# A change to a kernel

A Trainium2 kernel in raw Bass. Each change is traced through the code before it is run; then its result is given, and at the end why.

## The inputs

From the reference program:

~~~python
D_MODEL = 1024
BATCH = 1
SEQ = 1024
DEPTH = 1
DEC_BATCH = 8
DEC_SEQ = 1
PAST_LEN = 2048
PAGE_SIZE = 128
FFN_DIM = 2816
RWKV_HEADS = 8
RWKV_HEAD = 64
RWKV_DIM = RWKV_HEADS * RWKV_HEAD
DECAY_LORA = 64
ICLR_LORA = 64
GATE_LORA = 128
RWKV_PROJ = 3 * RWKV_DIM + DECAY_LORA + ICLR_LORA + GATE_LORA
LNX_EPS = 64e-5
MLA_HEADS = 8
QK_NOPE = 64
QK_ROPE = 32
V_HEAD = 64
Q_LORA = 768
KV_LORA = 256
CACHE_W = KV_LORA + QK_ROPE
MLA_SCALE = (QK_NOPE + QK_ROPE) ** -0.5
ROPE_BASE = 10000.0
Q_BLOCK = 128
MEM_TOKENS = 256
MEM_HEADS = 4
MEM_HEAD_DIM = 128
MEM_DIM = MEM_HEADS * MEM_HEAD_DIM
N_BRANCH = 3
IN_PROJ = RWKV_PROJ + Q_LORA + KV_LORA + QK_ROPE + MEM_DIM + N_BRANCH * D_MODEL
IN_SPLITS = (RWKV_PROJ,
             RWKV_PROJ + Q_LORA,
             RWKV_PROJ + Q_LORA + KV_LORA,
             RWKV_PROJ + Q_LORA + KV_LORA + QK_ROPE,
             RWKV_PROJ + Q_LORA + KV_LORA + QK_ROPE + MEM_DIM)
RMS_EPS = 1e-6
PAGE_POOL_SPARE = 4
~~~

The reference program's inputs, by name, type and shape:

~~~text
x_prompt: float32 [1, 1024, 1024]
x_sample: float32 [8, 1, 1024]
cache_mla: float32 [1, 160, 128, 288]
state_rwkv: float32 [1, 8, 8, 64, 64]
state_shift: float32 [1, 8, 1792]
cache_mem_k: float32 [1, 8, 256, 4, 128]
cache_mem_v: float32 [1, 8, 256, 4, 128]
page_table: int32 [8, 16]
mem_prompt: float32 [1, 256, 1024]
ffn1_pre: float32 [1, 1024]
ffn1_post: float32 [1, 1024]
ffn1_gate: float32 [1, 1024, 2816]
ffn1_up: float32 [1, 1024, 2816]
ffn1_down: float32 [1, 2816, 1024]
mix_pre: float32 [1, 1024]
mix_post: float32 [1, 1024]
w_in: float32 [1, 1024, 6432]
rwkv_mu: float32 [1, 1792]
rwkv_w0: float32 [1, 512]
rwkv_w2: float32 [1, 64, 512]
rwkv_a0: float32 [1, 512]
rwkv_a2: float32 [1, 64, 512]
rwkv_g2: float32 [1, 128, 512]
rwkv_k_k: float32 [1, 512]
rwkv_k_a: float32 [1, 512]
rwkv_r_k: float32 [1, 8, 64]
rwkv_lnx_g: float32 [1, 512]
rwkv_lnx_b: float32 [1, 512]
rwkv_w_o: float32 [1, 512, 1024]
mla_q_norm: float32 [1, 768]
mla_w_qb: float32 [1, 768, 768]
mla_kv_norm: float32 [1, 256]
mla_w_uk: float32 [1, 256, 8, 64]
mla_w_uv: float32 [1, 256, 8, 64]
mla_w_o: float32 [1, 512, 1024]
mem_norm: float32 [1, 1024]
mem_w_k: float32 [1, 1024, 512]
mem_w_v: float32 [1, 1024, 512]
mem_w_o: float32 [1, 512, 1024]
w_out: float32 [1, 1024, 1024]
ffn2_pre: float32 [1, 1024]
ffn2_post: float32 [1, 1024]
ffn2_gate: float32 [1, 1024, 2816]
ffn2_up: float32 [1, 1024, 2816]
ffn2_down: float32 [1, 2816, 1024]
~~~

## The kernel

This version passes the check below. Parts that the changes do not touch are left out, as marked.

~~~python
import numpy as np
import concourse.bass as bass
from concourse import mybir
from contextlib import ExitStack
F32 = mybir.dt.float32
ALU = mybir.AluOpType
ACT = mybir.ActivationFunctionType
AX = mybir.AxisListType
P = 128
D = 1024
DT = D // P
SEQ = 1024
DEC = 8
T = SEQ + DEC
# ... lines 15 to 19 left out
class Count:
    def __init__(self, k, name):
        self.sem = k.nc.alloc_semaphore(name=name)
        k.semaphores.append(self.sem)
        self.n = 0
    def up(self, instruction, by=1):
        instruction.then_inc(self.sem, by)
        self.n += by
        return self.n
# ... lines 29 to 32 left out
        before, k.semaphores = k.semaphores, []
# ... lines 34 to 61 left out
    bank = [k.ps[s][:, :].rearrange("p (f t) -> p f t", f=4) for s in range(4)]
# ... lines 63 to 113 left out
def store_y(k, src):
# ... lines 115 to 120 left out
    bank = [k.ps[s][:, :].rearrange("p (f t) -> p f t", f=4) for s in range(4)]
    copied = Count(k, "y_lhs_copied")
    lhs = k.C[:, 0:2, 0:D].rearrange("p s (f t) -> p s f t", f=DT)
    with nc.Block() as block:
        @block.scalar
        def _(act):
            with act.Fori(0, n_tiles // 2) as pair:
                i = pair * 2
                for s in range(2):
                    act.wait_ge(transposed.sem, 2 * i + 2 * s + 2)
                    nc.scalar.activation(lhs[:, s], src[:, :, bass.ds((i + s) * P, P)], ACT.Copy).then_inc(copied.sem, 1)
# ... lines 132 to 181 left out
class InverseRms:
# ... lines 183 to 187 left out
        self.sums = k.ps[7][:, 0:n // 2 * 16].rearrange("p (i j) -> p j i", j=16)
        self.full = cols // P
        self.factor = k.psum_flat[:, 0:cols]
        self.act_s = Steps(k, name + "_squares", [("sq", f) for f in range(n)] + ["root"])
        self.dve_s = Steps(k, name + "_pairs", [("pair", i) for i in range(n // 2)] + ["sum", "inverse"])
        self.pe_s = Steps(k, name + "_sums", list(range(n // 2)) + ["spread"])
        self.chain = Count(k, name + "_inverse_chain")
    def columns(self, op):
        ins = op(self.k.rms_col[:, 0:self.full], self.sums[:, 0:self.full, :])
# ... lines 197 to 209 left out
    def on_dve(self, dve):
        for i in range(self.n // 2):
            a, b = self.slots[i % 2]
            self.act_s.wait(dve, ("sq", 2 * i + 1))
# ... lines 214 to 217 left out
        ins = self.columns(lambda out, x: self.k.nc.vector.reciprocal(out, out))
# ... lines 219 to 238 left out
def rms_norm(k, name, src, n, gain, dst=None, residual=None, half=1.0, cols=T, to_src=False, fetch=None):
# ... lines 240 to 246 left out
    with nc.Block() as block:
# ... lines 248 to 257 left out
        def add(eng, f):
# ... lines 259 to 281 left out
def project(k, name, x, kt, w_dram, col0, n, out):
# ... lines 283 to 288 left out
    def load(sp, s, i):
        sp.dma_start(w[:, s], src[:, :, bass.ds(col0 + i * P, P)]).then_inc(landed[s].sem, 16)
# ... lines 291 to 325 left out
        self.sem = k.nc.alloc_semaphore(name=name)
        k.semaphores.append(self.sem)
        self.steps, self.per, self.primed, self.at = list(steps), len(steps), primed, 0
# ... lines 329 to 334 left out
    def wait(self, eng, step, it=0, before=0):
        n = self.steps.index(step) + 1 + self.per * (int(self.primed) - before)
        eng.wait_ge(self.sem, it * self.per + n)
RH, RN = 8, 64
RD = RH * RN
RT = RD // P
RPROJ = 3 * RD + 64 + 64 + 128
RPT = RPROJ // P
CH = 64
# ... lines 344 to 357 left out
        self.banks = (6, 7, 0)
# ... lines 359 to 376 left out
def rwkv_vectors(k):
# ... lines 378 to 385 left out
    pe_s = Steps(k, "vec_products", [(m, j) for j in J for m in "za"] + ["sums"] + [("spread", j) for j in J])
    norms = HeadNorms(k)
    act_s = Steps(k, "vec_functions", ["tanh", "gate"] + [(m, j) for j in J for m in "sa"] +
                  ["root"] + [(m, j) for j in J for m in ("up", "down", "prev")])
    dve_s = Steps(k, "vec_elementwise", [(m, j) for j in J for m in ("sq",)] + ["inverse"] +
                  [("kn", j) for j in J] + [(m, j) for j in J for m in ("cum", "scaled")])
# ... lines 392 to 397 left out
    with nc.Block() as block:
# ... lines 399 to 404 left out
        def _(pe):
# ... lines 406 to 421 left out
            for j in J:
                dve_s.wait(pe, ("sq", j))
# ... lines 424 to 431 left out
        def _(act):
            act_s.done(nc.scalar.activation(low[0:64], low[0:64], ACT.Tanh), "tanh")
            act_s.done(nc.scalar.activation(gl, gl, ACT.Sigmoid), "gate")
            for j in J:
                pe_s.wait(act, ("z", j))
                for g in G:
                    ins = nc.scalar.activation(s_[:, j, grp(g)], k.ps[g][:, 0:TG], ACT.Sigmoid,
                                               bias=k.w0[:, j:j + 1])
                act_s.done(ins, ("s", j))
                pe_s.wait(act, ("a", j))
                for g in G:
                    ins = nc.scalar.activation(a_[:, j, grp(g)], k.ps[3 + g][:, 0:TG], ACT.Sigmoid,
                                               bias=k.a0[:, j:j + 1])
                act_s.done(ins, ("a", j))
            pe_s.wait(act, "sums")
# ... lines 447 to 453 left out
        def _(dve):
            def link(ins):
                chain.up(ins)
                dve.wait_ge(chain.sem, chain.n)
# ... lines 458 to 460 left out
                dve_s.done(nc.vector.tensor_tensor(k.A[:, 4 + j], kn[:, j], kn[:, j], ALU.mult), ("sq", j))
# ... lines 462 to 464 left out
            for j in J:
                pe_s.wait(dve, ("spread", j))
                norm = k.A[:, 4 + j]
                at = 512 * 3 * (j % 2)
# ... lines 469 to 491 left out
def rwkv_scan(k):
# ... lines 493 to 506 left out
    X = k.rw
# ... lines 508 to 519 left out
    bank = [[k.ps[4 * s + b][:, :] for b in range(4)] for s in R2]
    def half(b, lo, c):
        return b[:, lo:lo + RT * c].rearrange("p (h c) -> p h c", h=RT)
    pe_s = Steps(k, "scan_products",
                 [(m, s) for s in R2 for m in ("gram", "turned")] +
                 [(m, s, l) for l in LV for m in ("Y", "Z") for s in R2][:-1] +
                 [("W", 0), ("Z", 1, LV[-1]), ("U", 0), ("S", 0), ("W", 1), ("U", 1), ("O", 0), ("S", 1), ("O", 1)],
                 primed=True)
    act_s = Steps(k, "scan_copies",
                  [("turned", s) for s in R2] + [("Y", s, l) for l in LV for s in R2] +
                  [(m, s) for s in R2 for m in "WU"] + [("O", s) for s in R2], primed=True)
    dve_s = Steps(k, "scan_masks_and_sums",
                  [("gram", s) for s in R2] + [("first", s) for s in R2] +
                  [("T", s, l) for l in LV for s in R2] + [("state", s) for s in R2], primed=True)
# ... lines 534 to 538 left out
    with nc.Block() as block:
        @block.gpsimd
        def _(pool):
            nc.gpsimd.memset(ST[0][:, :, :], 0.0).then_inc(zeroed.sem, 1)
            with pool.Fori(0, NCH // 2) as it:
                for s in R2:
                    pe_s.wait(pool, ("O", s), it, before=1)
                    dve_s.wait(pool, ("state", s), it, before=1)
                    at = bass.ds((it * 2 + s) * CH, CH)
# ... lines 548 to 562 left out
        def _(pe):
            pe_s.prime(pe)
            pe.wait_ge(zeroed.sem, 1)
            def settled():
                pe.sem_inc(settled_at.sem, 1)
# ... lines 568 to 688 left out
        def _(dve):
            dve_s.prime(dve)
            with dve.Fori(0, NCH // 2) as it:
# ... lines 692 to 699 left out
                for s in R2:
# ... lines 701 to 703 left out
                    nc.vector.tensor_tensor(Tm[s], Tm[s], k.ident4, ALU.add).then_inc(chain.sem, 1)
# ... lines 705 to 717 left out
                for s in R2:
                    pe_s.wait(dve, ("S", s), it)
# ... lines 720 to 727 left out
def rwkv_sample_step(k):
# ... lines 729 to 731 left out
    W = k.W[:, :, :].rearrange("p s c -> p (s c)")
    S = W[:, 0:2048].rearrange("p (i j) -> p i j", j=RN)
# ... lines 734 to 757 left out
    with nc.Block() as block:
        @block.sync
        def _(sp):
            sp.dma_start(S, state).then_inc(state_landed.sem, 16)
# ... lines 762 to 773 left out
            sp.dma_start(state_out, S).then_inc(stored.sem, 16)
# ... lines 775 to 812 left out
        def _(dve):
            def link(ins):
                chain.up(ins)
                dve.wait_ge(chain.sem, chain.n)
# ... lines 817 to 828 left out
            nc.vector.tensor_tensor(S, S, tmp, ALU.add).then_inc(stepped.sem, 1)
            dve.wait_ge(stepped.sem, 1)
            link(nc.vector.tensor_tensor(tmp, S, over_rows(0), ALU.mult))
            nc.vector.tensor_reduce(o, tmp, AX.X, ALU.add).then_inc(stepped.sem, 1)
@stage
def rwkv_finish(k):
# ... lines 835 to 838 left out
    pe_s = Steps(k, "fin_sums", [x for j in range(RT + 1) for x in
                 ([("mean", j), ("bonus", j)] if j < RT else []) + ([("var", j - 1)] if j else [])] +
                 ["sums"] + [(m, j) for j in J for m in ("spread", "g")])
    act_s = Steps(k, "fin_functions", [("sq", j) for j in J] + ["root"] + [("g", j) for j in J])
    dve_s = Steps(k, "fin_elementwise", [x for j in J for x in [("rk", j), ("centred", j), ("bonus", j)]] + ["inverse"] +
                  [("norm", j) for j in J])
# ... lines 845 to 849 left out
    with nc.Block() as block:
# ... lines 851 to 854 left out
        def _(pe):
            pe.wait_ge(landed.sem, 16)
            for j in range(RT + 1):
# ... lines 858 to 870 left out
                if j:
                    act_s.wait(pe, ("sq", j - 1))
# ... lines 873 to 887 left out
        def _(act):
# ... lines 889 to 891 left out
            pe_s.wait(act, "sums")
            act_s.done(norms.each(lambda c, x: nc.scalar.activation(c, x, ACT.Sqrt, scale=1.0 / RN,
                                                                    bias=k.lnx_eps[0:2 * RT, 0:1])), "root")
# ... lines 895 to 900 left out
        def _(dve):
            def link(ins):
                chain.up(ins)
                dve.wait_ge(chain.sem, chain.n)
# ... lines 905 to 970 left out
def ffn_core(k, name, w_gate, w_up, w_down):
# ... lines 972 to 982 left out
    pe_s = Steps(k, name + "_products", gu_steps + dn_steps, primed=True)
# ... lines 984 to 986 left out
    act_s = Steps(k, name + "_functions", steps_of(("sig", "hi")), primed=True)
    dve_s = Steps(k, name + "_sums", steps_of(("silu", "h", "lo")) + dn_steps, primed=True)
# ... lines 989 to 994 left out
    def load(sp, u, i):
# ... lines 996 to 1000 left out
        for m in range(2):
            sp.dma_start(raw[u][:, m * D:(m + 1) * D].rearrange("p (f c) -> p f c", f=DT),
                         gu_src[m][:, :, bass.ds((i * 2 + t) * P, P)]).then_inc(landed[u].sem, 16)
    with nc.Block() as block:
# ... lines 1005 to 1008 left out
        def _(sp):
# ... lines 1010 to 1013 left out
            def refill(u, it, i):
                dve_s.wait(sp, ("w", u), it)
                sp.sem_inc(k.settled.sem, 1)
# ... lines 1017 to 1133 left out
class SplitWeights:
# ... lines 1135 to 1143 left out
    def loads(self, sp):
        self.load(sp, 0, 0)
        self.load(sp, 1, 1)
        if self.n > 2:
            with sp.Fori(0, self.n // 2 - 1) as it:
                for s in range(2):
                    sp.wait_ge(self.low_made[s].sem, it + 1)
                    sp.sem_inc(self.k.settled.sem, 1)
# ... lines 1152 to 1155 left out
    def low(self, dve, s, m):
        dve.wait_ge(self.high_made[s].sem, m + 1)
        self.k.nc.vector.tensor_tensor(self.parts[s][:, 1, :], self.raw[s], self.parts[s][:, 0, :].bitcast(F32),
                                       ALU.subtract).then_inc(self.low_made[s].sem, 1)
# ... lines 1160 to 1168 left out
        ins = k.nc.tensor.matmul(out, parts[:, a, cols], k.XR[:, b, f, grp(g)],
                                 start=first and n == 0, stop=last and n == 2)
# ... lines 1171 to 1228 left out
def rwkv_project(k):
# ... lines 1230 to 1246 left out
    before = k.sq[:, 1, 0:RPT * DEC].rearrange("p (j b) -> p j b", b=DEC)
# ... lines 1248 to 1250 left out
    with nc.Block() as block:
# ... lines 1252 to 1309 left out
        def _(dve):
# ... lines 1311 to 1318 left out
            def once(it, last):
                for s in range(2):
# ... lines 1321 to 1333 left out
                    nc.vector.tensor_copy(k.mu_now[:, 0:1], k.mu[:, bass.ds(j, 1)]).then_inc(chain.sem, 1)
# ... lines 1335 to 1356 left out
MH_, RT_ = 8, 4
NOPE, ROPE, VH = 64, 32, 64
QH = NOPE + ROPE
QL, KVL = 768, 256
QT, KT = QL // P, KVL // P
CW = KVL + ROPE
MLA_SCALE = QH ** -0.5
PAST, PAGE = 2048, 128
NPAGE = PAST // PAGE
MEM, MH = 256, 4
MTOK = MEM // P
MEM_SCALE = P ** -0.5
# ... lines 1369 to 1372 left out
NEG = -1e30
# ... lines 1374 to 1384 left out
    pe_s = Steps(k, "pe_products", ["key", "swap"] + [("rows", i) for i in range(NQ + 1)])
    act_s = Steps(k, "pe_copies", ["w", "key"] + [("rows", i) for i in range(NQ + 1)])
    dve_s = Steps(k, "pe_rotated", ["w", "cos", "sin", "key"])
# ... lines 1388 to 1461 left out
def prompt_attention(k, name, mla):
# ... lines 1463 to 1469 left out
    scale = MLA_SCALE if mla else MEM_SCALE
# ... lines 1471 to 1488 left out
    order = []
    for i in range(nq + 2):
        order += [("S", i)] * (i < nq) + [("T", i - 1)] * (1 <= i <= nq) + [("O", i - 2)] * (i >= 2)
    pe_s = Steps(k, name + "_products",
                 [(s, x) for s in S2 for x in (head_steps[:-1] + ["swap", "v"] if mla else head_steps) + order],
                 primed=True)
    act_s = Steps(k, name + "_functions",
                  [(s, x) for s in S2 for x in head_steps + [y for y in order for y in
                   ([("exp", y[1])] if y[0] == "S" else [("T", y[1])] if y[0] == "T" else [("O", y[1])])]],
                  primed=True)
    dve_s = Steps(k, name + "_softmax",
                  [(s, x) for s in S2 for x in ["q"] + [(m, i) for i in range(nq) for m in ("max", "prob")]],
                  primed=True)
# ... lines 1502 to 1504 left out
    per_chain = 2 * ((1 if mla else 0) + 2 * nq)
    with nc.Block() as block:
        @block.sync
        def _(sp):
            with sp.Fori(0, heads // 2) as it:
                for s in S2:
                    h = it * 2 + s
                    pe_s.wait(sp, (s, "v" if mla else ("q", NT - 1)), it, before=1)
                    if mla:
                        sp.dma_start(wq[s], k.io["mla_w_qb"][0].rearrange("(f p) n -> p f n", p=P)[:, :, bass.ds(h * QH, QH)])\
                            .then_inc(landed[s].sem, 16)
                        sp.dma_start(wk[s], k.io["mla_w_uk"][0].rearrange("(f p) h n -> p f (h n)", p=P)
                                     [:, :, bass.ds(h * NOPE, NOPE)]).then_inc(landed[s].sem, 16)
                        sp.dma_start(wv[s], k.io["mla_w_uv"][0].rearrange("(f p) h n -> p f (h n)", p=P)
                                     [:, :, bass.ds(h * VH, VH)]).then_inc(landed[s].sem, 16)
                    else:
                        sp.dma_start(wq[s].rearrange("p (f c) -> p f c", f=DT),
                                     k.io["w_in"][0].rearrange("(f p) n -> p f n", p=P)
                                     [:, :, bass.ds(COL_MEM + h * P, P)]).then_inc(landed[s].sem, 16)
        if not mla:
            @block.gpsimd
            def _(pool):
                with pool.Fori(0, heads // 2) as it:
                    for s in S2:
                        pe_s.wait(pool, (s, ("q", NT - 1)), it, before=1)
                        pool.wait_ge(landed[s].sem, it * 16 + 16)
                        pool.sem_inc(k.settled.sem, 1)
# ... lines 1532 to 1537 left out
                        pool.sem_inc(k.settled.sem, 1)
# ... lines 1539 to 1543 left out
        def _(pe):
            def settled():
                pe.sem_inc(k.settled.sem, 1)
            pe_s.prime(pe)
            with pe.Fori(0, heads // 2) as it:
                for s in S2:
# ... lines 1550 to 1566 left out
                    if mla:
                        for g in G:
                            for f in range(KT):
                                ins = nc.tensor.matmul(k.ps[3 + g][0:NOPE, 0:TG], wk[s][:, f], k.C[:, 14 + f, grp(g)],
                                                       start=(f == 0), stop=(f == KT - 1))
                            pe_s.done(ins, (s, ("k", g)))
                        act_s.wait(pe, (s, ("q", NT - 1)), it)
                        settled()
# ... lines 1575 to 1578 left out
                        for t in range(NQ):
                            for f in range(KT):
                                ins = nc.tensor.matmul(k.ps[7][:, t * VH:(t + 1) * VH],
                                                       k.C[:, 14 + f, t * P:(t + 1) * P], wv[s][:, f],
                                                       start=(f == 0), stop=(f == KT - 1))
# ... lines 1584 to 1586 left out
                    for m, i in order:
                        if m == "S":
# ... lines 1589 to 1592 left out
                            if i >= 2:
                                act_s.wait(pe, (s, ("exp", i - 2)), it)
                            for b in range((keys[i] + 511) // 512):
# ... lines 1596 to 1601 left out
                                if last:
                                    ins = nc.tensor.matmul(out[:, n - P:n], k.ident[:, :], k.causal[:, :],
                                                           start=False, stop=True)
                        elif m == "T":
# ... lines 1606 to 1608 left out
                            for b in range(blocks[i]):
                                ins = nc.tensor.transpose(k.ps[4 + b // 4][:, (b % 4) * P:(b % 4 + 1) * P],
                                                          prob[i % 2][:, b * P:(b + 1) * P], k.ident[:, :])
                        else:
# ... lines 1613 to 1616 left out
                            settled()
# ... lines 1618 to 1623 left out
        def _(act):
            act_s.prime(act)
            with act.Fori(0, heads // 2) as it:
                for s in S2:
# ... lines 1628 to 1639 left out
                    for m, i in order:
                        if m == "S":
                            dve_s.wait(act, (s, ("max", i)), it)
                            act_s.done(nc.scalar.activation(prob[i % 2][:, 0:keys[i]], k.psw[i % 2][:, 0:keys[i]],
                                                            ACT.Exp, scale=scale, bias=k.nmax[:, i % 2:i % 2 + 1],
                                                            accum_out=k.rsum[:, i % 2:i % 2 + 1]), (s, ("exp", i)))
                        elif m == "T":
# ... lines 1647 to 1649 left out
                        else:
                            pe_s.wait(act, (s, ("O", i)), it)
                            lo = VH * s if mla else 0
                            at = bass.ds(it, 1) if mla else bass.ds(it * 2 + s, 1)
                            out = (k.A[:, 0:4] if mla else k.C[:, 8:12])[lo:lo + wide, at, i * P:(i + 1) * P]
# ... lines 1655 to 1658 left out
        def _(dve):
            dve_s.prime(dve)
            with dve.Fori(0, heads // 2) as it:
                links[0] = 0
                def link(ins):
                    links[0] += 1
                    ins.then_inc(chain.sem, 1)
                    dve.wait_ge(chain.sem, it * per_chain + links[0])
                for s in S2:
                    q_s = (k.q_dec if mla else k.qm_dec)[0:depth, bass.ds(it * 2 + s, 1), :]
                    q_cols = q_buf[s][0:depth, SEQ:T].rearrange("p (a t) -> p a t", a=1)
                    if mla:
                        pe_s.wait(dve, (s, "swap"), it)
                        act_s.wait(dve, (s, ("q", NT - 1)), it)
                        for g in G:
                            nc.vector.tensor_tensor(k.sq[pe_rows, 0, grp(g)], k.ps[g][pe_rows, 0:TG], sin[:, grp(g)],
                                                    ALU.mult)
                        link(nc.vector.tensor_tensor(k.sq[pe_rows, 1, :], q_buf[s][pe_rows, :], cos, ALU.mult))
                        dve_s.done(nc.vector.tensor_tensor(q_buf[s][pe_rows, :], k.sq[pe_rows, 0, :],
                                                           k.sq[pe_rows, 1, :], ALU.add), (s, "q"))
# ... lines 1679 to 1683 left out
                    for i in range(nq):
                        nmax, rsum = k.nmax[:, i % 2:i % 2 + 1], k.rsum[:, i % 2:i % 2 + 1]
                        pe_s.wait(dve, (s, ("S", i)), it)
                        link(nc.vector.tensor_reduce(nmax, k.psw[i % 2][:, 0:keys[i]], AX.X, ALU.max))
                        dve_s.done(nc.vector.tensor_scalar(nmax, nmax, -scale, None, ALU.mult), (s, ("max", i)))
                        act_s.wait(dve, (s, ("exp", i)), it)
                        link(nc.vector.reciprocal(rsum, rsum))
                        dve_s.done(nc.vector.tensor_scalar(prob[i % 2][:, 0:keys[i]], prob[i % 2][:, 0:keys[i]],
                                                           rsum, None, ALU.mult), (s, ("prob", i)))
            assert 2 * links[0] == per_chain * 2
@stage
def decode_attention(k):
    nc = k.nc
    NS = 4
    ng = NPAGE // 4
    wuk = k.C[:, 0, 0:KT * 512].rearrange("p (f c) -> p f c", f=KT)
    wuv = k.C[:, 1, 0:KT * 512].rearrange("p (f c) -> p f c", f=KT)
    cache = k.Bc
    wukT = k.W[0:NOPE, 0, 0:MH_ * KVL].rearrange("p (h c) -> p h c", h=MH_)
    cT = [[k.W[:, 1 - z, 512 * f:512 * (f + 1)] for f in range(KT + 1)] for z in range(2)]
    turned = [k.ps[0:3], k.ps[3:6]]
    nT = k.W[:, 1, 1536:1540]
    misc = k.W[:, 1, 1600:2816]
# ... lines 1707 to 1730 stand in the diff
    qpe_moved = Count(k, "dec_qpe_moved")
    landed = [Count(k, f"dec_cache_landed{s}") for s in range(NS)]
    landed_sw = [Count(k, f"dec_cache_landed_sw{s}") for s in range(NS)]
    pe_s = Steps(k, "dec_products", order, primed=True)
# ... lines 1735 to 1743 stand in the diff
        if s:
            steps.wait(eng, (s - 1, x), it)
        else:
            steps.wait(eng, (NS - 1, x), it, before=1)
    def pages(eng, it, s, part):
        b = it * NS + s
        pe_s.wait(eng, (s, "ctx"), it, before=1)
        eng.sem_inc(pages_may_land.sem, 1)
        with eng.Fori(0, NPAGE // 4) as pair:
            at = []
            for i in range(2):
                page = pair * 4 + (2 * i + part)
                at.append(eng.value_load(k.pages[0:1, bass.ds(b * NPAGE + page, 1)], min_val=0, max_val=n_phys - 1))
            for i in range(2):
                eng.dma_start(cache[:, s, bass.ds(pair * 4 + (2 * i + part), 1), :],
                              k.io["cache_mla"][0, bass.ds(at[i], 1)].rearrange("a p c -> p a c"))\
                    .then_inc((landed_sw if part else landed)[s].sem, 16)
    with nc.Block() as block:
        @block.sync
        def _(sp):
# ... lines 1764 to 1766 left out
            with sp.Fori(0, DEC // NS) as it:
                for s in range(NS):
                    pages(sp, it, s, 0)
                    sp.dma_start(cache[0:1, s, NPAGE, :], k.io["rows_sample"][0, bass.ds(it * NS + s, 1), 0, :])\
                        .then_inc(landed[s].sem, 16)
        @block.gpsimd
        def _(pool):
            with pool.Fori(0, DEC // NS) as it:
                for s in range(NS):
                    pages(pool, it, s, 1)
        @block.tensor
        def _(pe):
            def settled():
                pe.sem_inc(k.settled.sem, 1)
            pe.wait_ge(setup.sem, 32)
            for j in range(4):
                for i in range(4):
                    h, f = (4 * j + i) // KT, (4 * j + i) % KT
                    ins = nc.tensor.transpose(k.ps[j][0:NOPE, i * P:(i + 1) * P], wuk[:, f, h * NOPE:(h + 1) * NOPE],
                                              k.ident[:, :])
                set_pe.done(ins, ("wukT", j))
            set_act.wait(pe, ("wukT", 3))
            for f in range(KT):
                for h in range(MH_):
                    ins = nc.tensor.matmul(k.ps[4][:, (f * MH_ + h) * DEC:(f * MH_ + h + 1) * DEC],
                                           wukT[:, h, f * P:(f + 1) * P], k.q_dec[0:NOPE, h, :], start=True, stop=True)
            set_pe.done(ins, "qlat")
            pe_s.prime(pe)
            set_act.wait(pe, "qlat")
            with pe.Fori(0, DEC // NS) as it:
                for s, x in order:
                    if x == ("T", 0):
                        pe.wait_ge(landed[s].sem, (it + 1) * (16 * (NPAGE // 2 + 1)))
                        pe.wait_ge(landed_sw[s].sem, (it + 1) * (8 * NPAGE))
                    if x[0] == "T":
                        g = x[1]
                        for done in (act_s, dve_s):
                            if g >= 2:
                                done.wait(pe, (s, ("T", g - 2)), it)
                            else:
                                wait_before(done, pe, s, ("T", g + 2), it)
                        for f in range(KT + 1):
                            n = P if f < KT else ROPE
                            for i in range(4):
                                ins = nc.tensor.transpose(turned[g % 2][f][0:n, i * P:(i + 1) * P],
                                                          cache[:, s, 4 * g + i, f * P:f * P + n], k.ident[:, :])
                    elif x[0] == "S":
# ... lines 1814 to 1827 stand in the diff
                        for f in range(KT + 1):
                            n = P if f < KT else ROPE
                            ins = nc.tensor.transpose(own_turned[0:n, f:f + 1], cache[0:1, s, NPAGE, f * P:f * P + n],
                                                      k.ident[0:1, 0:1])
                    elif x == "nS":
                        act_s.wait(pe, (s, "nT"), it)
# ... lines 1834 to 1861 stand in the diff
                    ins = nc.tensor.matmul(k.ps[0][lo:lo + VH, (h // 2) * DEC:(h // 2 + 1) * DEC],
                                           wuv[:, f, h * VH:(h + 1) * VH], ctx[:, f, h, :],
                                           start=(f == 0), stop=(f == KT - 1))
            ins.then_inc(out_pe.sem, 1)
        def wait_turned(eng, s, g, it):
            pe_s.wait(eng, (s, ("T", g)), it)
            if g >= 2:
                pe_s.wait(eng, (s, ("S", g - 2)), it)
            else:
                wait_before(pe_s, eng, s, ("S", g + 2), it)
        @block.scalar
        def _(act):
            for j in range(4):
                set_pe.wait(act, ("wukT", j))
                dst = k.W[0:NOPE, 0, 512 * j:512 * (j + 1)]
                set_act.done(nc.scalar.activation(dst, k.ps[j][0:NOPE, :], ACT.Copy), ("wukT", j))
            set_pe.wait(act, "qlat")
            for f in range(KT):
                ins = nc.scalar.activation(qlat[:, f].rearrange("p b h -> p h b"),
                                           k.ps[4][:, f * 64:(f + 1) * 64].rearrange("p (h b) -> p h b", h=MH_), ACT.Copy)
            set_act.done(ins, "qlat")
            act_s.prime(act)
            with act.Fori(0, DEC // NS) as it:
                for s, x in act_order:
                    if x[0] == "T":
                        g = x[1]
                        wait_turned(act, s, g, it)
                        nc.scalar.activation(cT[g % 2][0], turned[g % 2][0][:, :], ACT.Copy)
                        ins = nc.scalar.activation(cT[g % 2][2][0:ROPE], turned[g % 2][2][0:ROPE, :], ACT.Copy)
                    elif x == "nT":
# ... lines 1892 to 1900 stand in the diff
        @block.vector
        def _(dve):
            set_act.wait(dve, "qlat")
            dve.wait_ge(qpe_moved.sem, 16)
            dve_s.prime(dve)
            with dve.Fori(0, DEC // NS) as it:
                links[0] = 0
                def link(ins):
                    links[0] += 1
                    ins.then_inc(chain.sem, 1)
                    dve.wait_ge(chain.sem, it * per_chain + links[0])
                for s, x in dve_order:
                    if x == "q":
                        wait_before(pe_s, dve, s, ("S", ng - 1), it)
                        nc.vector.tensor_copy(q_now[:, 0:KT, :].unsqueeze(2), qlat[:, :, bass.ds(it * NS + s, 1), :])
                        ins = nc.vector.tensor_copy(q_now[0:ROPE, KT, :].unsqueeze(2), qpe[:, :, bass.ds(it * NS + s, 1)])
                    elif x[0] == "T":
# ... lines 1918 to 1949 stand in the diff
    mT = k.C[:, 8:10, :].rearrange("p a t -> p (a t)")[:, 0:DT * MEM].rearrange("p (f t) -> p f t", f=DT)
    w = [k.C[:, 13 + 4 * m:17 + 4 * m, :].rearrange("p a t -> p (a t)")[:, 0:4096].rearrange("p (f c) -> p f c", f=DT)
         for m in range(2)]
    raw = [k.W[:, t, 0:D] for t in range(MTOK)]
    rows = [k.C[:, 10, 0:MTOK * 512].rearrange("p (t c) -> p t c", t=MTOK), k.memV]
    landed = Count(k, "mem_landed")
    wlanded = Count(k, "mem_w_landed")
    low_landed = Count(k, "mem_u_low_landed")
    pe_s = Steps(k, "mem_turned", range(4))
    act_s = Steps(k, "mem_copied", range(4))
    with nc.Block() as block:
        @block.sync
        def _(sp):
            for t in range(MTOK):
                sp.dma_start(raw[t], k.io["mem_prompt"][0, t * P:(t + 1) * P, :]).then_inc(landed.sem, 16)
            for m, src in enumerate((k.io["mem_w_k"], k.io["mem_w_v"])):
                sp.dma_start(w[m], src[0].rearrange("(f p) n -> p f n", p=P)).then_inc(wlanded.sem, 16)
        @block.gpsimd
        def _(pool):
            pool.dma_start(k.XR[:, 1], k.u_low).then_inc(low_landed.sem, 16)
        @block.tensor
        def _(pe):
            pe.wait_ge(landed.sem, 32)
            for x in range(4):
                t, q = divmod(x, 2)
                for f in range(4):
                    ins = nc.tensor.transpose(k.ps[x][:, f * P:(f + 1) * P], raw[t][:, (4 * q + f) * P:(4 * q + f + 1) * P],
                                              k.ident[:, :])
                pe_s.done(ins, x)
        @block.scalar
        def _(act):
            for x in range(4):
                t, q = divmod(x, 2)
                pe_s.wait(act, x)
                act_s.done(nc.scalar.activation(mT[:, 4 * q:4 * q + 4, t * P:(t + 1) * P],
                                                k.ps[x][:, :].rearrange("p (f t) -> p f t", f=4), ACT.Copy), x)
    rms_norm(k, "mem_norm", mT, DT, gain, cols=MEM)
    pe_s = Steps(k, "mem_multiplied", [(m, t) for m in range(2) for t in range(MTOK)] + ["kT0", "kT1"])
    act_s = Steps(k, "mem_rows", [(m, t) for m in range(2) for t in range(MTOK)] + ["kT0", "kT1"])
    stored = Count(k, "mem_stored")
    with nc.Block() as block:
        @block.tensor
        def _(pe):
            pe.wait_ge(wlanded.sem, 32)
            for m in range(2):
                for t in range(MTOK):
                    for f in range(DT):
                        ins = nc.tensor.matmul(k.ps[2 * m + t][:, :], mT[:, f, t * P:(t + 1) * P], w[m][:, f, :],
# ... lines 1998 to 2000 left out
            for t in range(MTOK):
                for h in range(MH):
                    ins = nc.tensor.transpose(k.ps[4 + t][:, h * P:(h + 1) * P], rows[0][:, t, h * P:(h + 1) * P],
                                              k.ident[:, :])
# ... lines 2005 to 2027 left out
def decode_memory(k):
# ... lines 2029 to 2031 left out
    NS = 4
    keys = [k.spare_w[:, 3072 + D * i:3072 + D * (i + 1)].rearrange("p (t c) -> p t c", t=MTOK) for i in range(NS)]
    vals = [k.C[:, i, 0:D].rearrange("p (t c) -> p t c", t=MTOK) for i in (12, 13, 14, 15, 16, 18, 19, 20)]
    prod = k.C[:, 17, 0:1024].rearrange("p (t c) -> p t c", t=MTOK)
    sc = k.W[:, 1, 0:64].rearrange("p (b t h) -> p b t h", b=DEC, t=MTOK)
    mx, m1, dg = k.W[:, 1, 64:96], k.W[0:32, 1, 96:97], k.W[0:32, 1, 100:132]
    rs = k.W[:, 1, 132:164]
    pe_s = Steps(k, "dm_products", ["q"] + [("laid", b) for b in B8] + ["mT", "mB", "sum"] + [("o", b) for b in B8])
    act_s = Steps(k, "dm_copies", ["q", "exp"])
    dve_s = Steps(k, "dm_softmax", [("s", b) for b in B8] + ["mx", "diag", "sub", "rs", "out"])
    klanded = [Count(k, f"dm_keys_landed{s}") for s in range(NS)]
# ... lines 2043 to 2046 left out
    with nc.Block() as block:
        @block.sync
        def _(sp):
            for b in range(NS):
                sp.dma_start(keys[b], rows(k.io["cache_mem_k"], b)).then_inc(klanded[b].sem, 16)
            for b in range(NS):
# ... lines 2053 to 2055 left out
                sp.dma_start(keys[b], rows(k.io["cache_mem_k"], b + NS)).then_inc(klanded[b].sem, 16)
        @block.tensor
        def _(pe):
            for h in range(MH):
                ins = nc.tensor.transpose(k.ps[0][0:DEC, h * P:(h + 1) * P], k.qm_dec[:, h, :], k.ident[:, :])
            pe_s.done(ins, "q")
            act_s.wait(pe, "q")
            for b in B8:
                if b >= 2:
                    dve_s.wait(pe, ("s", b - 2))
                pe_s.done(nc.tensor.matmul(k.ps[6 + b % 2][:, :], k.ident[0:DEC, b:b + 1].to_broadcast([DEC, P]), qrow,
                                           start=True, stop=True), ("laid", b))
            dve_s.wait(pe, "mx")
            pe_s.done(nc.tensor.transpose(k.ps[1][0:32, 0:P], mx, k.ident[:, :]), "mT")
            dve_s.wait(pe, "diag")
            pe_s.done(nc.tensor.matmul(k.ps[2][:, 0:32], k.ones[0:32, :], dg, start=True, stop=True), "mB")
            act_s.wait(pe, "exp")
            pe_s.done(nc.tensor.matmul(k.ps[3][:, 0:64], k.ones[:, :], sc.rearrange("p b t h -> p (b t h)"),
                                       start=True, stop=True), "sum")
            for b in B8:
                pe.wait_ge(vlanded[b].sem, 16)
                for h in range(MH):
                    for t in range(MTOK):
                        ins = nc.tensor.matmul(k.ps[4][:, b * MH + h:b * MH + h + 1], vals[b][:, t, h * P:(h + 1) * P],
                                               sc[:, b, t, h:h + 1], start=(t == 0), stop=(t == MTOK - 1))
                pe_s.done(ins, ("o", b))
        @block.scalar
        def _(act):
            pe_s.wait(act, "q")
            act_s.done(nc.scalar.activation(qrow, k.ps[0][0:DEC, :], ACT.Copy), "q")
            dve_s.wait(act, "sub")
            act_s.done(nc.scalar.activation(sc, sc, ACT.Exp, scale=MEM_SCALE), "exp")
        @block.vector
        def _(dve):
            def link(ins):
                chain.up(ins)
                dve.wait_ge(chain.sem, chain.n)
            for b in B8:
                dve.wait_ge(klanded[b % NS].sem, 16 * (b // NS + 1))
# ... lines 2095 to 2097 left out
                link(nc.vector.tensor_tensor(prod, keys[b % NS], k.ps[6 + b % 2].unsqueeze(1).to_broadcast([P, MTOK, 512]),
                                             ALU.mult))
                dve_s.done(nc.vector.tensor_reduce(sc[:, b], prod.rearrange("p t (h c) -> p t h c", h=MH), AX.X, ALU.add),
                           ("s", b))
            dve_s.wait(dve, ("s", DEC - 1))
            dve_s.done(nc.vector.tensor_tensor(mx.rearrange("p (b h) -> p b h", b=DEC), sc[:, :, 0], sc[:, :, 1], ALU.max),
                       "mx")
            pe_s.wait(dve, "mT")
            link(nc.vector.tensor_reduce(m1, k.ps[1][0:32, 0:P], AX.X, ALU.max))
            dve_s.done(nc.vector.tensor_scalar(dg, k.ident[0:32, 0:32], m1, None, ALU.mult), "diag")
            pe_s.wait(dve, "mB")
            top = k.ps[2][:, 0:32].rearrange("p (b h) -> p b h", b=DEC)
            dve_s.done(nc.vector.tensor_tensor(sc, sc, top.unsqueeze(2).to_broadcast([P, DEC, MTOK, MH]), ALU.subtract),
                       "sub")
            pe_s.wait(dve, "sum")
            sums = k.ps[3][:, 0:64].rearrange("p (b t h) -> p b h t", b=DEC, t=MTOK)
            link(nc.vector.tensor_reduce(rs.rearrange("p (b h) -> p b h", b=DEC), sums, AX.X, ALU.add))
            dve_s.done(nc.vector.reciprocal(rs, rs), "rs")
            dve_s.wait(dve, "rs")
# ... lines 2117 to 2121 left out
def merge(k):
# ... lines 2123 to 2133 left out
    pe_s = Steps(k, "merge_products", steps, primed=True)
    act_s = Steps(k, "merge_functions", work, primed=True)
    dve_s = Steps(k, "merge_sums", [x for m in work for x in ([m] if m[0] == "w" or m[0] == 0 else [("mult",) + m, m])],
                  primed=True)
# ... lines 2138 to 2150 left out
    with nc.Block() as block:
        @block.sync
        def _(sp):
# ... lines 2154 to 2158 left out
            def refill(j, last):
                for b in B3:
                    if b:
                        dve_s.wait(sp, ("w", b), j)
                        sp.sem_inc(k.settled.sem, 1)
                        load_gate(sp, b, j + 1)
                    pe_s.wait(sp, (b, NT - 1), j)
                    sp.sem_inc(k.settled.sem, 1)
                    load_out(sp, b, j + 1)
                if not last:
                    dve_s.wait(sp, ("w", 0), j)
                    sp.sem_inc(k.settled.sem, 1)
# ... lines 2171 to 2243 left out
                    dve_s.done(nc.vector.tensor_tensor(t, t, x, ALU.mult), ("mult",) + m)
# ... lines 2245 to 2273 left out
def build(nc, dram, outs):
# ... lines 2275 to 2278 left out
    with ExitStack() as ctx:
        k.ctx = ctx
        def sb(name, shape):
            return ctx.enter_context(nc.sbuf_tensor(name, shape, F32))
        base = (nc.sbuf_base + 31) // 32 * 32
        sb("area", [P, (3 * DT + 4) * T + 18 * D + 8])
        def at(name, shape, first, dtype=F32):
# ... lines 2286 to 2294 left out
        k.spare_w = at("spare_w", [P, 15 * RT * P], (2 * DT + FT) * T)
        k.wraw = at("wraw", [P, 3, 2 * D], (3 * DT + 4) * T + 12 * D)
        k.rs, k.sq = sb("rs", [P, T]), sb("sq", [P, 2, T])
        k.t3 = k.sq[:, :, :].rearrange("p a t -> p (a t)")[:, 0:NT * TG].rearrange("p (g t) -> p g t", g=NT)
        k.t6 = k.sq[:, :, :].rearrange("p a t -> p (a t)").rearrange("p (g t) -> p g t", g=2 * NT)
        k.ident, k.ones, k.headones = sb("ident", [P, P]), sb("ones", [P, P]), sb("headones", [P, P])
# ... lines 2301 to 2338 left out
        at, v = 0, {}
# ... lines 2340 to 2349 left out
        with nc.Block() as block:
            @block.gpsimd
            def _(pool):
                nc.gpsimd.memset(k.ones[:, :], 1.0).then_inc(ms.sem, 1)
# ... lines 2354 to 2398 left out
~~~

## The check

Each version is built for the chip and then run in the instruction-level simulator with its race detector on. The run must end, and the outputs must be finite and agree with the reference within bounds. A version can fail by a data race, a semaphore race, a deadlock, NaN or inf, wrong values, a read of memory that it has not written, or a refusal by the build. The simulator fills memory that was never written with NaN and refuses most reads of bytes that still belong to an earlier tile. The race detector takes semaphore waits and drains, with what follows from them, as order. Queue order serves between TensorE's matmuls and transposes, except in the row-tile case below; on another engine it does not order a compute instruction's write after an earlier compute instruction's read, whatever the distance. It also counts as data races, when nothing orders them, two engines on one PSUM bank and 32-partition quadrant, reads included; two matmuls from different row tiles of one tiling mode into one bank and quadrant; and two Pool instructions in which different Q7 cores both read or both write the same 16 partitions, the cores being counted from each operand's start partition. A wait on an engine's compute instruction covers its earlier compute instructions. Most reads of SBUF or PSUM bytes last written under another tensor's name are refused, padding included.

## Change 1, to the kernel above

~~~diff
--- before.py
+++ after.py
@@ -1707,24 +1707,25 @@
     qlat = misc[:, 0:KT * 64].rearrange("p (f b h) -> p f b h", f=KT, b=DEC)
     qpe = misc[0:ROPE, 128:192].rearrange("p (h b) -> p h b", b=DEC)
     q_now = misc[:, 192:192 + 24].rearrange("p (f h) -> p f h", f=3)
-    sc = misc[:, 256:256 + 136].rearrange("p (g h) -> p g h", h=MH_)
-    mx, m8, dg = misc[:, 400:408], misc[0:8, 408:409], misc[0:8, 416:424]
-    rs = misc[:, 432:440]
+    NK = PAST + 1
+    sc = k.sq[0:MH_, :, :].rearrange("p a t -> p (a t)")[:, 0:NK]
+    tops, ntop, total, rs = misc[0:MH_, 400:405], misc[0:MH_, 408:409], misc[0:MH_, 412:413], misc[0:MH_, 416:417]
+    scT = misc[:, 256:256 + 136].rearrange("p (g h) -> p g h", h=MH_)
+    ctx_rows = k.spare_w[0:MH_, 5632:5632 + DEC * KVL].rearrange("p (b c) -> p b c", b=DEC)
     ctx = misc[:, 448:448 + 128].rearrange("p (f h b) -> p f h b", f=KT, h=MH_)
-    scores, own_score = k.ps[6][:, 0:128], k.ps[6][0:1, 128:136]
-    own_turned, tops_turned, tops = k.ps[7][:, 0:4], k.ps[7][0:MH_, 8:8 + P], k.ps[7][:, 136:144]
-    sums, context = k.ps[7][:, 256:392], k.ps[7][:, 400:400 + KT * MH_]
-    order = []
+    scores = k.ps[6][0:MH_, :]
+    own_turned, own_score = k.ps[7][:, 0:4], k.ps[7][0:MH_, 4:5]
+    weights_turned, context = k.ps[7][:, 8:144], k.ps[7][0:MH_, 256:512]
+    order, act_order, dve_order = [], [], []
     for s in range(NS + 1):
         def of(slot, *steps):
             return [(slot, x) for x in steps] if 0 <= slot < NS else []
-        order += of(s, ("T", 0)) + of(s - 1, "mT") + of(s, ("T", 1)) + of(s - 1, "mB") + of(s, ("S", 0), ("T", 2))
-        order += of(s - 1, "ctx") + of(s, ("S", 1), ("T", 3), "nT", ("S", 2), "nS", ("S", 3))
-    act_order, dve_order = [], []
-    for s in range(NS + 1):
-        act_order += of(s, ("T", 0), ("T", 1)) + of(s - 1, "exp") + of(s, ("T", 2), ("T", 3), "nT")
-        dve_order += of(s, "q", ("T", 0)) + of(s - 1, "diag") + of(s, ("T", 1)) + of(s - 1, "sub") + of(s, ("T", 2))
-        dve_order += of(s - 1, "rs", "ctx") + of(s, ("T", 3), "mx")
+        order += of(s, ("T", 0)) + of(s - 1, "pT") + of(s, ("T", 1)) + of(s - 1, "ctx")
+        order += of(s, ("S", 0), ("T", 2), ("S", 1), "nT", ("T", 3), ("S", 2), "nS", ("S", 3))
+        act_order += of(s - 1, "exp") + of(s, ("T", 0)) + of(s - 1, "pT")
+        act_order += of(s, ("T", 1), ("c", 0), ("T", 2), ("c", 1), "nT", ("T", 3), ("c", 2), ("c", 3))
+        dve_order += of(s, "q", ("T", 0), ("T", 1)) + of(s - 1, "ctx")
+        dve_order += of(s, ("m", 0), ("T", 2), ("m", 1), ("T", 3), ("m", 2), "own", ("m", 3), "top")
     setup = Count(k, "dec_setup_landed")
     set_pe = Steps(k, "dec_setup_products", [("wukT", j) for j in range(4)] + ["qlat"])
     set_act = Steps(k, "dec_setup_copies", [("wukT", j) for j in range(4)] + ["qlat"])
@@ -1735,9 +1736,10 @@
     act_s = Steps(k, "dec_copies", act_order, primed=True)
     dve_s = Steps(k, "dec_softmax", dve_order, primed=True)
     chain = Count(k, "dec_chain")
-    per_chain = 4 * NS
+    per_chain = 2 * NS
     pages_may_land = Count(k, "dec_pages_may_land")
     out_pe = Count(k, "dec_out_multiplied")
+    ctx_turned, ctx_copied = Count(k, "dec_ctx_turned"), Count(k, "dec_ctx_copied")
     links = [0]
     n_phys = k.io["cache_mla"].shape[1]
     def wait_before(steps, eng, s, x, it):
@@ -1814,14 +1816,16 @@
                         g = x[1]
                         act_s.wait(pe, (s, ("T", g)), it)
                         dve_s.wait(pe, (s, ("T", g)), it)
-                        if g == 0:
-                            wait_before(dve_s, pe, s, "mx", it)
-                        for i in range(4):
-                            for f in range(KT + 1):
-                                n = P if f < KT else ROPE
-                                o = (4 * g + i) * MH_
-                                ins = nc.tensor.matmul(scores[:, o:o + MH_], cT[g % 2][f][0:n, i * P:(i + 1) * P],
-                                                       q_now[0:n, f, :], start=(f == 0), stop=(f == KT))
+                        for done, m in ((act_s, "c"), (dve_s, "m")):
+                            if g:
+                                done.wait(pe, (s, (m, g - 1)), it)
+                            else:
+                                wait_before(done, pe, s, (m, ng - 1), it)
+                        settled()
+                        for f in range(KT + 1):
+                            n = P if f < KT else ROPE
+                            ins = nc.tensor.matmul(scores, q_now[0:n, f, :], cT[g % 2][f][0:n, :],
+                                                   start=(f == 0), stop=(f == KT))
                     elif x == "nT":
                         wait_before(dve_s, pe, s, "ctx", it)
                         settled()
@@ -1834,28 +1838,32 @@
                         settled()
                         for f in range(KT + 1):
                             n = P if f < KT else ROPE
-                            ins = nc.tensor.matmul(own_score, nT[0:n, f:f + 1], q_now[0:n, f, :],
+                            ins = nc.tensor.matmul(own_score, q_now[0:n, f, :], nT[0:n, f:f + 1],
                                                    start=(f == 0), stop=(f == KT))
-                    elif x == "mT":
-                        dve_s.wait(pe, (s, "mx"), it)
+                    elif x == "pT":
+                        act_s.wait(pe, (s, "exp"), it)
                         settled()
-                        ins = nc.tensor.transpose(tops_turned, mx, k.ident[:, :])
-                    elif x == "mB":
-                        dve_s.wait(pe, (s, "diag"), it)
+                        for g in range(NPAGE):
+                            nc.tensor.transpose(weights_turned[:, g * MH_:(g + 1) * MH_], sc[:, g * P:(g + 1) * P],
+                                                k.ident[0:MH_, 0:MH_])
+                        ins = nc.tensor.transpose(weights_turned[0:1, NPAGE * MH_:(NPAGE + 1) * MH_], sc[:, PAST:NK],
+                                                  k.ident[0:MH_, 0:MH_])
+                    else:
+                        act_s.wait(pe, (s, "pT"), it)
                         settled()
-                        ins = nc.tensor.matmul(tops, k.ones[0:8, :], dg, start=True, stop=True)
-                    else:
-                        act_s.wait(pe, (s, "exp"), it)
-                        nc.tensor.matmul(sums, k.ones[:, :], sc.rearrange("p g h -> p (g h)"), start=True, stop=True)
-                        for f in range(KT):
-                            out = context[:, f * MH_:(f + 1) * MH_]
-                            for g in range(NPAGE):
-                                nc.tensor.matmul(out, cache[:, s, g, f * P:(f + 1) * P], sc[:, g, :],
-                                                 start=(g == 0), stop=False)
-                            ins = nc.tensor.matmul(out, cache[0:1, s, NPAGE, f * P:(f + 1) * P], sc[0:1, NPAGE, :],
-                                                   start=False, stop=True)
+                        for g in range(NPAGE):
+                            nc.tensor.matmul(context, scT[:, g, :], cache[:, s, g, 0:KVL], start=(g == 0), stop=False)
+                        ins = nc.tensor.matmul(context, scT[0:1, NPAGE, :], cache[0:1, s, NPAGE, 0:KVL],
+                                               start=False, stop=True)
                     pe_s.done(ins, (s, x))
             dve_s.wait(pe, (NS - 1, "ctx"), DEC // NS - 1)
+            for b in range(DEC):
+                for f in range(KT):
+                    at = (f * DEC + b) * MH_
+                    ins = nc.tensor.transpose(k.ps[1][:, at:at + MH_], ctx_rows[:, b, f * P:(f + 1) * P],
+                                              k.ident[0:MH_, 0:MH_])
+            ins.then_inc(ctx_turned.sem, 1)
+            pe.wait_ge(ctx_copied.sem, 1)
             for h in range(MH_):
                 lo = (h % 2) * VH
                 for f in range(KT):
@@ -1892,9 +1900,19 @@
                         pe_s.wait(act, (s, "nT"), it)
                         nc.scalar.activation(nT[:, 0:2], own_turned[:, 0:2], ACT.Copy)
                         ins = nc.scalar.activation(nT[0:ROPE, 2:3], own_turned[0:ROPE, 2:3], ACT.Copy)
+                    elif x[0] == "c":
+                        g = x[1]
+                        pe_s.wait(act, (s, ("S", g)), it)
+                        ins = nc.scalar.activation(sc[:, g * 512:(g + 1) * 512], scores, ACT.Copy)
+                    elif x == "pT":
+                        pe_s.wait(act, (s, "pT"), it)
+                        nc.scalar.activation(scT[:, 0:NPAGE, :], weights_turned[:, 0:NPAGE * MH_]
+                                             .rearrange("p (g h) -> p g h", h=MH_), ACT.Copy)
+                        ins = nc.scalar.activation(scT[0:1, NPAGE, :], weights_turned[0:1, NPAGE * MH_:], ACT.Copy)
                     else:
-                        dve_s.wait(act, (s, "sub"), it)
-                        ins = nc.scalar.activation(sc, sc, ACT.Exp, scale=MLA_SCALE)
+                        dve_s.wait(act, (s, "top"), it)
+                        act_s.wait(act, (s, ("c", ng - 1)), it)
+                        ins = nc.scalar.activation(sc, sc, ACT.Exp, scale=MLA_SCALE, bias=ntop, accum_out=total)
                     act_s.done(ins, (s, x))
             act.wait_ge(out_pe.sem, 1)
             nc.scalar.activation(k.A[:, 0:4, SEQ:T], k.ps[0][:, 0:4 * DEC].rearrange("p (j b) -> p j b", b=DEC), ACT.Copy)
@@ -1918,32 +1936,27 @@
                         g = x[1]
                         wait_turned(dve, s, g, it)
                         ins = nc.vector.tensor_copy(cT[g % 2][1], turned[g % 2][1][:, :])
-                    elif x == "mx":
-                        link(nc.vector.memset(sc[:, NPAGE, :], NEG))
-                        pe_s.wait(dve, (s, ("S", ng - 1)), it)
-                        nc.vector.tensor_copy(sc[:, 0:NPAGE, :], scores.rearrange("p (g h) -> p g h", h=MH_))
-                        link(nc.vector.tensor_copy(sc[0:1, NPAGE, :], own_score))
-                        ins = nc.vector.tensor_reduce(mx, sc.rearrange("p g h -> p h g"), AX.X, ALU.max)
-                    elif x == "diag":
-                        pe_s.wait(dve, (s, "mT"), it)
-                        link(nc.vector.tensor_reduce(m8, tops_turned, AX.X, ALU.max))
-                        ins = nc.vector.tensor_scalar(dg, k.ident[0:8, 0:8], m8, None, ALU.mult)
-                    elif x == "sub":
-                        pe_s.wait(dve, (s, "mB"), it)
-                        ins = nc.vector.tensor_tensor(sc, sc, tops.unsqueeze(1).to_broadcast([P, NPAGE + 1, MH_]),
-                                                      ALU.subtract)
-                    elif x == "rs":
+                    elif x[0] == "m":
+                        pe_s.wait(dve, (s, ("S", x[1])), it)
+                        ins = nc.vector.tensor_reduce(tops[:, x[1]:x[1] + 1], scores, AX.X, ALU.max)
+                    elif x == "own":
+                        pe_s.wait(dve, (s, "nS"), it)
+                        nc.vector.tensor_copy(tops[:, ng:ng + 1], own_score)
+                        ins = nc.vector.tensor_copy(sc[:, PAST:NK], own_score)
+                    elif x == "top":
+                        dve_s.wait(dve, (s, ("m", ng - 1)), it)
+                        link(nc.vector.tensor_reduce(ntop, tops, AX.X, ALU.max))
+                        ins = nc.vector.tensor_scalar(ntop, ntop, -MLA_SCALE, None, ALU.mult)
+                    else:
                         pe_s.wait(dve, (s, "ctx"), it)
-                        link(nc.vector.tensor_reduce(rs, sums.rearrange("p (g h) -> p h g", h=MH_), AX.X, ALU.add))
-                        ins = nc.vector.reciprocal(rs, rs)
-                    else:
-                        dve_s.wait(dve, (s, "rs"), it)
-                        ins = nc.vector.tensor_tensor(ctx[:, :, :, bass.ds(it * NS + s, 1)],
-                                                      context.rearrange("p (f h a) -> p f h a", f=KT, a=1),
-                                                      rs.unsqueeze(1).unsqueeze(3).to_broadcast([P, KT, MH_, 1]),
-                                                      ALU.mult)
+                        link(nc.vector.reciprocal(rs, total))
+                        ins = nc.vector.tensor_scalar(ctx_rows[:, bass.ds(it * NS + s, 1), :],
+                                                      context.rearrange("p (a c) -> p a c", a=1), rs, None, ALU.mult)
                     dve_s.done(ins, (s, x))
             assert links[0] == per_chain
+            dve.wait_ge(ctx_turned.sem, 1)
+            nc.vector.tensor_copy(ctx, k.ps[1][:, 0:KT * DEC * MH_].rearrange("p (f b h) -> p f h b", f=KT, b=DEC))\
+                .then_inc(ctx_copied.sem, 1)
 @stage
 def memory_keys(k, gain):
     nc = k.nc
~~~

### Trace

1. Hunks in order.
- Views: `sc` becomes `k.sq[0:8]` flattened, 2049 columns. `tops`, `ntop`, `total`, `rs` are small columns of `misc`, `scT` is `misc` 256:392, and `ctx_rows` is `k.spare_w[0:8, 5632:7680]`.
- Banks: `scores` is all of `k.ps[6][0:8]`. Bank 7 holds `own_turned` 0:4, `own_score` 4:5, `weights_turned` 8:144 and `context` 256:512.
- Orders: steps `mT`, `mB`, `diag`, `sub`, `rs`, `mx` go; `pT`, `c`, `m`, `own`, `top` come.
- Counters: `per_chain` becomes 2*NS; `ctx_turned` and `ctx_copied` are new.
- PE: S(g) becomes three matmuls [n,8] by [n,512]. `nS` has its operands swapped, `pT` is 17 transposes, `ctx` is 17 matmuls, and 16 transposes into `k.ps[1]` follow the loop.
- ACT: `c` copies scores, `pT` copies weights, `exp` takes a bias and an accumulator.
- DVE: `m` reduces scores, then `own`, `top` and `ctx`; a final copy of `ctx` follows.

2. Shapes and space. NK = 2049, and `k.sq` flattened has 2*1032 = 2064 columns, so `sc` fits. `spare_w` is [P, 15*4*128 = 7680], and 5632+8*256 = 7680, exactly its end. In `misc`, 400:405, 408, 412 and 416 are disjoint from scT's end at 392 and from `ctx` at 448. `scores` is 512 fp32, one bank. `context` is 256 fp32 from 256, ending at 512, inside bank 7. Whether the region under `spare_w` overlaps `k.Bc` rests on omitted lines; that stays open.

3. Operand rules. S(g): stationary `q_now[0:n, f, :]` [n,8], moving `cT` [n,512], out [8,512]: legal. `pT`: in [8,128], identity [8,8], out [128,8]; the last has in [8,1], out [1,8]. `ctx`: [128,8] by [128,256] gives [8,256], and the own row uses one partition of each operand. No DVE instruction takes two PSUM tensors. All PSUM data is fp32.

4. Deadlock question, taking a middle slot s. PE runs T0(s), pT(s-1), T1(s), ctx(s-1), S0, T2, S1, nT, T3, S2, nS, S3. ACT runs exp(s-1), T0(s), pT(s-1), T1, c0, T2, c1, nT, T3, c2, c3. DVE runs q, T0, T1, ctx(s-1), m0, T2, m1, T3, m2, own, m3, top. PE S1 needs c0 and m0, which need S0. PE nS needs ACT nT, which comes after c1 and so after S1. DVE `own` needs nS, while PE S3 needs only m2 and T3. `exp` needs top and c3. Each edge points backward; no cycle. The fifth round drains slot 3.

5. Chain count: `top` has one link and `ctx` has one, over four slots: 8 = `per_chain`. The assert holds.

6. Does `sc` get overwritten too early? c0(s) follows ACT's `pe_s.wait(act, (s, "pT"), it)` for s-1, so PE has read `sc`. DVE's `own` write comes after its wait for PE ctx(s-1), which PE issued after pT. `exp` waits for `("c", 3)` and `top`, and `top` waits for `("m", 3)`, which covers `own`. Closed.

7. Small statistics. `tops` is rewritten by m0(s) after the linked reduce of top(s-1), whose chain wait stands between. `ntop` is rewritten after DVE waited for PE ctx(s-1), which followed exp through pT. `total` is rewritten by exp(s) after top(s), which stands behind the linked reciprocal of ctx(s-1). `rs`: the next reciprocal follows top's wait on `("m", 3)`, covering the earlier scaling. These are ordered.

8. Bank 7 between engines. ACT nT reads after PE nT; PE nS waits for `act_s` nT; DVE `own` reads after nS. PE pT waits for exp, which waits for top and so for `own`. ACT pT reads, then PE ctx waits for `act_s` pT; DVE ctx reads after PE ctx, and PE nT of the next slot waits for DVE ctx. Fully serialised.

9. Bank 6 between engines. The writer is PE S(g). There are now two readers:
- ACT: `pe_s.wait(act, (s, ("S", g)), it)` then `activation(sc[:, g * 512:(g + 1) * 512], scores, ACT.Copy)`.
- DVE: `pe_s.wait(dve, (s, ("S", x[1])), it)` then `tensor_reduce(tops[:, x[1]:x[1] + 1], scores, AX.X, ALU.max)`.
PE against both is closed, since S(g+1) waits for `("c", g)` and `("m", g)`, and S0 for the previous slot's c3 and m3. The question is what orders the two readers.

10. Trip it=0, s=0, g=0. ACT passes T1 and waits only on S0; DVE passes T1 and waits only on S0. Both are released by the same increment. ACT's c0 has no wait on `dve_s`, and DVE's m0 none on `act_s`. Could order arrive indirectly? The first later meeting point is PE S1, which waits for both; it orders neither against the other. The same holds at g = 1, 2. At g = 3, `top` waits only on DVE's own m3, and `exp` comes after c3 on ACT, so c3 and m3 are unordered as well.

11. The Trainium skill's PSUM page states that ScalarE and VectorE reading one bank and 32-partition quadrant together raise `PSUM_COLLISION`, read with read included, with wrong data mostly returned. Both accesses are bank 6, partitions 0:8, quadrant 0. The check counts this as a data race. By contrast, the `T` copies split by bank: ACT takes banks 0 and 2 of a set and DVE takes bank 1. The removed code had only DVE reading `scores`.

12. Tail. PE waits for the last DVE ctx, transposes into bank 1 (last read by DVE T copies, already covered), and increments `ctx_turned`; DVE copies, and PE waits for `ctx_copied`. The 128 columns fit and the f, b, h layout matches. Ordered.

13. Weighing: arithmetic, shapes and progress look sound on the printed lines. The one fault is c(g) against m(g) on bank 6, present from the first page group on every schedule, since no semaphore links them. The expected result is a reported PSUM bank conflict, a data race.

Verdict before the run: it fails with a data race (chance of passing: 4 in 100).

### Result

The version failed with a data race.

~~~text
PsumBankConflict: PSUM bank conflict (core 0): Activation READ(banks) and the earlier DVE READ(banks) both use PSUM bank 6, partitions 0-31, and nothing orders them: the earlier instruction is DVE instruction #1393 and engine Activation is only synchronized with DVE instructions through #1391.
Prior Instruction I-7934 : DVE TensorReduce wait:S[dec_products]>=R[DVE_tmp_7931] out=[dt.float32@W_52_set+4816:[[5632, 8], [1, 1]]] in=[dt.float32@banks_set+3072:[[4096, 8], [1, 512]]] op=AluOpType.max axis=AxisListType.X  update:S[dec_softmax]++1
Current Instruction I-7675 : ACT Activation wait:S[dec_products]>=R[Activation_tmp_7672] out=[dt.float32@sq_set:[[2064, 8], [1, 512]]] in=[dt.float32@banks_set+3072:[[4096, 8], [1, 512]], 0, 1, 0] func=ActivationFunctionType.Copy  update:S[dec_copies]++1
~~~

## Trying a fix

Steps 9 to 11 found this: `ACT.Copy` in `c` (I-7675) and the `ALU.max` reduce in `m` (I-7934, DVE #1393) read bank 6, partitions 0-31, while ACT knows DVE only through #1391. `m` must wait for `c` of its group; S(g+1) already waits for both.

~~~diff
--- before.py
+++ after.py
@@ -1939,4 +1939,5 @@
                     elif x[0] == "m":
                         pe_s.wait(dve, (s, ("S", x[1])), it)
+                        act_s.wait(dve, (s, ("c", x[1])), it)
                         ins = nc.vector.tensor_reduce(tops[:, x[1]:x[1] + 1], scores, AX.X, ALU.max)
                     elif x == "own":
~~~

The reduce of each group now follows ACT's copy of it, and the next copy follows S(g+1), which waits for `m`. Progress holds: before c(g), ACT needs only T copies, nT and the previous slot's exp and pT, none of which needs m(g). No counter total changes. The remaining risk is a fault hidden so far, chiefly where `ctx_rows` in `k.spare_w` lies relative to `k.Bc`, which rests on left-out lines. Chance of passing: 80 in 100.

The patched version passed the check.

The pass confirms the order in the simulator; the patched version was not run on a chip. It cures the fault: the two reads of bank 6 can no longer overlap. The mirror wait, `c` on `("m", g)`, would also serve. The forecast's "ACT needs only T copies, nT and the previous slot's exp and pT" is false: `c` also waits for S(g), which after g = 0 needs c(g-1) and m(g-1). Neither needs m(g), so the conclusion that progress holds stands.

## Why change 1 failed

The rule is the check's and the Trainium skill's PSUM page's: two engines on one bank and quadrant collide, reads included, with no hardware arbitration. When the reads overlap, a chip raises `PSUM_COLLISION` and mostly returns wrong data; the shared release makes overlap likely. Before the change, DVE was the only engine to read `scores`, so ordering it against the matmuls was enough.

The trace in hindsight. The forecast before the first run was right, and steps 9 to 11 decided it. Recounted: `sc` 2049 of 2064 columns, `ctx_rows` ending at 7680, 8 chain links, 17 transposes, 17 context matmuls and 128 tail columns all stand. Step 4's "PE S3 needs only m2 and T3" is false as written: S3 also waits for ACT's `("c", 2)`. That copy needs only earlier steps, so the finding of no cycle stands. Step 2 left open whether `spare_w` overlaps `k.Bc`, on left-out lines; the patched version keeps `ctx_rows`, so the simulator accepts that placement. The patch leaves the operand forms of step 3 and the step orders of step 4 in place and adds one edge, from `c` to `m`; the pass supports them in the simulator only.

To carry over. When a change gives a 32-partition quadrant of a PSUM bank a second reading engine, check that the two readers are ordered against each other, not only each against the matmul before and after.
